# A change to a kernel

A Trainium2 kernel in raw Bass. Each change is traced through the code before it is run; then its result is given, and at the end why.

## The inputs

From the reference program:

~~~python
D_MODEL = 1024
BATCH = 1
SEQ = 1024
DEPTH = 1
DEC_BATCH = 8
DEC_SEQ = 8
PAST_LEN = 8192
PAGE_SIZE = 128
HEAD_DIM = 64
N_HEADS_A = D_MODEL // 128
WIDTH_A = N_HEADS_A * HEAD_DIM
WIDTH_B = D_MODEL - WIDTH_A
MIX_WIDTH = WIDTH_A + WIDTH_B
DILATED_BRANCHES = ((128, 1), (512, 4), (2048, 16))
WIN_MAX = 2048
CONV_WIDTH = 31
D_FF = 2816
N_MEM = 256
N_HEADS_X = 4
HEAD_DIM_X = D_MODEL // N_HEADS_X
EPS = 1e-6
kernel_name = 'hybrid_dilated_conformer_decoder_step'
_drawn_inputs = setup_inputs
def setup_inputs(seed: int = 0) -> dict:
    key = jax.random.key(seed)
    ks = iter(jax.random.split(key, 48))
    nrm = lambda shape, scale: jax.random.normal(next(ks), shape, jnp.float32) * scale
    gain = lambda shape: 1.0 + nrm(shape, 0.02)
    w_buf = min(WIN_MAX, PAST_LEN)
    L = DEPTH
    return {
        'x_prompt': nrm((BATCH, SEQ, D_MODEL), 1.0),
        'x_sample': nrm((DEC_BATCH, DEC_SEQ, D_MODEL), 1.0),
        'mem_prompt': nrm((BATCH, N_MEM, D_MODEL), 1.0),
        'cache_win_k': nrm((L, DEC_BATCH, w_buf, N_HEADS_A, HEAD_DIM), 1.0),
        'cache_win_v': nrm((L, DEC_BATCH, w_buf, N_HEADS_A, HEAD_DIM), 1.0),
        'cache_conv': nrm((L, DEC_BATCH, CONV_WIDTH - 1, WIDTH_B), 0.5),
        'cache_mem_k': nrm((L, DEC_BATCH, N_MEM, N_HEADS_X, HEAD_DIM_X), 1.0),
        'cache_mem_v': nrm((L, DEC_BATCH, N_MEM, N_HEADS_X, HEAD_DIM_X), 1.0),
        'ffn1_norm': gain((L, D_MODEL)),
        'ffn1_gate': nrm((L, D_MODEL, D_FF), D_MODEL ** -0.5),
        'ffn1_up': nrm((L, D_MODEL, D_FF), D_MODEL ** -0.5),
        'ffn1_down': nrm((L, D_FF, D_MODEL), D_FF ** -0.5),
        'mix_norm': gain((L, D_MODEL)),
        'w_in': nrm((L, D_MODEL, 3 * WIDTH_A + 2 * WIDTH_B), D_MODEL ** -0.5),
        'conv_w': nrm((L, CONV_WIDTH, WIDTH_B), CONV_WIDTH ** -0.5),
        'conv_b': nrm((L, WIDTH_B), 0.02),
        'conv_ln_g': gain((L, WIDTH_B)),
        'conv_ln_b': nrm((L, WIDTH_B), 0.02),
        'w_out': nrm((L, MIX_WIDTH, D_MODEL), MIX_WIDTH ** -0.5),
        'xattn_norm': gain((L, D_MODEL)),
        'mem_norm': gain((L, D_MODEL)),
        'w_cq': nrm((L, D_MODEL, N_HEADS_X * HEAD_DIM_X), D_MODEL ** -0.5),
        'w_ck': nrm((L, D_MODEL, N_HEADS_X * HEAD_DIM_X), D_MODEL ** -0.5),
        'w_cv': nrm((L, D_MODEL, N_HEADS_X * HEAD_DIM_X), D_MODEL ** -0.5),
        'w_co': nrm((L, N_HEADS_X * HEAD_DIM_X, D_MODEL), (N_HEADS_X * HEAD_DIM_X) ** -0.5),
        'ffn2_norm': gain((L, D_MODEL)),
        'ffn2_gate': nrm((L, D_MODEL, D_FF), D_MODEL ** -0.5),
        'ffn2_up': nrm((L, D_MODEL, D_FF), D_MODEL ** -0.5),
        'ffn2_down': nrm((L, D_FF, D_MODEL), D_FF ** -0.5),
        'final_norm': gain((D_MODEL,)),
    }
def setup_inputs(seed=0):
    import zlib
    import numpy as np
    out = dict(_drawn_inputs(seed))
    spreads = {}
    factors = {'ffn1_norm': 6.81,
     'mix_norm': 2.694,
     'conv_b': 3.682,
     'conv_ln_g': 50.52,
     'conv_ln_b': 59.304,
     'xattn_norm': 23.089,
     'mem_norm': 8.644,
     'ffn2_norm': 26.368,
     'final_norm': 25.104,
     'cache_win_k': 2.756,
     'cache_win_v': 3.339}
    for name, (base, spread) in spreads.items():
        noise = np.random.default_rng([zlib.crc32(name.encode()), seed]).standard_normal(out[name].shape)
        drawn = base * np.exp(spread * noise) if base else spread * noise
        out[name] = __import__('jax').numpy.asarray(drawn.astype(out[name].dtype))
    for name, factor in factors.items():
        out[name] = (out[name] * factor).astype(out[name].dtype)
    return out
~~~

## The kernel

This version passes the check below. Parts that the changes do not touch are left out, as marked.

~~~python
from collections import defaultdict
from contextlib import ExitStack
import concourse.bass as bass
import numpy as np
from concourse import mybir
F32 = mybir.dt.float32
F32R = mybir.dt.float32r
ALU = mybir.AluOpType
ACT = mybir.ActivationFunctionType
AX = mybir.AxisListType
P = 128
D = 1024
KT = D // P
SEQ, NB, TS = 1024, 8, 8
TSAMP = NB * TS
T = SEQ + TSAMP
CHUNKS = [(0, 384), (384, 384), (768, T - 768)]
NC = len(CHUNKS)
# ... lines 19 to 22 left out
CT = WA // P
CONVW = 31
PAD = CONVW - 1
NMEM, HX, HDX = 256, 4, 256
# ... lines 27 to 33 left out
QT = SEQ // P
MT = NMEM // P
SLOTS = 4
# ... lines 37 to 48 left out
def prompt_bias():
    part = np.arange(P)
# ... lines 51 to 57 left out
def sample_bias():
    part = np.arange(P)
# ... lines 60 to 62 left out
    pos = np.concatenate([blocks, np.broadcast_to(WBUF + np.arange(TS), (2, TS))], axis=1)
    d = WBUF + np.arange(TS)[None, :, None] - pos[:, None, :]
# ... lines 65 to 68 left out
    return b.reshape(2 * H * TS, NKEY).astype(np.float32)
def decoder_layer(nc, I, O):
    ctx = ExitStack()
    def sem(name):
        return ctx.enter_context(nc.semaphore(name))
    def alloc(stack, name, shape, dt=F32):
        return stack.enter_context(nc.sbuf_tensor(name, shape, dt))
    z = nc.dram_tensor("z_scratch", (20 * P, T), F32).ap()
    zx = nc.dram_tensor("zx_scratch", (KT * P, T), F32).ap()
    mix = nc.dram_tensor("mix_scratch", (KT * P, T), F32).ap()
    mixx = nc.dram_tensor("mixx_scratch", (KT * P, T), F32).ap()
    mkT = nc.dram_tensor("mkT_scratch", (KT * P, NMEM), F32).ap()
    x = alloc(ctx, "x", [P, KT, T])
    raw = alloc(ctx, "raw", [P, 2, KT, P])
    wh = alloc(ctx, "wh", [P, SLOTS, KT, P], F32R)
    wl = alloc(ctx, "wl", [P, SLOTS, KT, P], F32R)
    ident = alloc(ctx, "ident", [P, P])
    ones = alloc(ctx, "ones", [P, P])
    vecs = alloc(ctx, "vecs", [P, 60])
    taps = alloc(ctx, "taps", [P, CT, CONVW])
# ... lines 89 to 95 stand in the diff
        with ExitStack() as f:
            bh = alloc(f, "bh", [P, 2, KT, P], F32R)
            bl = alloc(f, "bl", [P, 2, KT, P], F32R)
            hidh = alloc(f, "hidh", [P, 2, T], F32R)
            hidl = alloc(f, "hidl", [P, 2, T], F32R)
            sg = alloc(f, "sg", [P, 2, 384])
            ht = alloc(f, "ht", [P, 2, 384])
            sq = alloc(f, "sq", [P, 4, 384])
            tb = alloc(f, "tb", [P, 3, 384])
            rs = alloc(f, "rs", [P, NC, 384])
        with ExitStack() as f:
# ... lines 107 to 111 left out
            taps_in = alloc(f, "taps_in", [CONVW, WA])
            cc_in = alloc(f, "cc_in", [4 * PAD, 2, WA])
# ... lines 114 to 117 left out
            vvT = xin[:, 0:2].rearrange("p a (k n) -> p (a k) n", n=NMEM)
        with ExitStack() as f:
            stage = alloc(f, "stage", [P, 2, T])
        with ExitStack() as f:
            mixin = alloc(f, "mixin", [P, NC, KT, 384])
        with ExitStack() as f:
            ytok = alloc(f, "ytok", [P, 2, D])
# ... lines 125 to 133 stand in the diff
        ucs = alloc(g, "ucs", [4 * PAD, 3, WA])
        mrs = alloc(g, "mrs", [P, NC, 384])
        mu = alloc(g, "mu", [P, NC, 384])
    early.close()
    ahead = ExitStack()
    sbias = alloc(ahead, "sbias", [P, NKEY])
    Qall = alloc(ahead, "Qall", [P, CT, TSAMP])
    Kall = alloc(ahead, "Kall", [P, CT, TSAMP])
    Kw = [alloc(ahead, "Kw0", [P, OB + RB, WA])]
    with ExitStack() as g:
        qT = alloc(g, "qT", [P, 2, SEQ])
        kTp = alloc(g, "kTp", [P, 2, SEQ])
        vT = alloc(g, "vT", [P, 2, SEQ])
        pb = alloc(g, "pb", [P, 2, 2, BW])
        qs = alloc(g, "qs", [P, 2, SEQ])
        kc = alloc(g, "kc", [P, 2, SEQ])
        vc = alloc(g, "vc", [P, 2, SEQ])
# ... lines 151 to 155 left out
        oT = alloc(g, "oT", [P, 2, SEQ])
        stat = alloc(g, "stat", [P, 4, 3, 2])
        O2 = alloc(g, "O2", [P, 2, 2, HD])
        ks = alloc(g, "ks", [P, 2, CT, TSAMP])
        kvs = alloc(g, "kvs", [TSAMP, 2, WA])
# ... lines 161 to 192 left out
    ps = ctx.enter_context(nc.psum_tensor("ps", [P, 8, 512], F32))
# ... lines 194 to 197 left out
    unit_done = sem("unit_done")
# ... lines 199 to 201 left out
    OUT = O
    W = {n: I[n].rearrange("o (k p) n -> p (o k) n", p=P) for n in
         ("ffn1_gate", "ffn1_up", "ffn2_gate", "ffn2_up", "w_in", "w_out", "w_cq", "w_ck", "w_cv", "w_co")}
    DOWN = {n: I[n].rearrange("o f n -> (o f) n") for n in ("ffn1_down", "ffn2_down")}
    plan = [("w_ck", 8), ("w_cv", 8), ("ffn1", 6 * FG), ("w_in", 20), ("w_out", 8), ("w_cq", 8), ("w_co", 8),
            ("ffn2", 6 * FG)]
    UNIT, COL, ROW = {}, {}, {}
    u = c = r = 0
    for n, k in plan:
        UNIT[n], COL[n], ROW[n] = u, c, r
# ... lines 212 to 214 left out
    class Sems:
        def __init__(self, tag, shared=None, base=None):
            self.tag, self.made, self.base = tag, {} if shared is None else shared, defaultdict(int, base or {})
        def __getitem__(self, n):
            if n not in self.made:
                self.made[n] = sem(f"{self.tag}_{n}")
            return self.made[n]
    S = {n: Sems(n) for n in ("st", "mk", "conv", "pa", "sa", "xa", "xs")}
    def of_norm(nc_, split=True):
        return {"sq": KT * nc_, "summed": KT * nc_, "var": nc_, "std": nc_, "rstd": nc_,
                "t": KT * nc_ * split, "hi": KT * nc_ * split, "h": KT * nc_}
    def of_proj(n, stored):
        return {"part": 2 * n, "free": 3 * n} | {f"st{w}": 8 * stored for w in range(2)}
    of_split = {"hi": NC * KT, "h": NC * KT, "in0": 16, "in1": 16, "in2": 16}
    of_ffn = {"gate": 4 * FG, "up": 4 * FG, "prod": 6 * FG, "res": NC * KT * FG, "sg": 6 * FG, "hhi": 6 * FG,
              "hid": 6 * FG, "down": (NC * KT - 1) * FG}
# ... lines 231 to 237 stand in the diff
        for name, v in adds.items():
            base[name] += v
    block = ctx.enter_context(nc.Block())
    x_tok = I["x_prompt"].rearrange("b t d -> (b t) d")
    xs_tok = I["x_sample"].rearrange("b t d -> (b t) d")
    mem_tok = I["mem_prompt"].rearrange("b t d -> (b t) d")
    rows = [("ffn1_norm", G_FFN1, 8), ("mix_norm", G_MIX, 8), ("xattn_norm", G_X, 8), ("mem_norm", G_MEM, 8),
            ("ffn2_norm", G_FFN2, 8), ("final_norm", G_FIN, 8), ("conv_b", V_CB, 4), ("conv_ln_g", V_LG, 4),
            ("conv_ln_b", V_LB, 4)]
# ... lines 247 to 255 left out
    WN, WP = len(wsteps), len(wsteps) // 2
# ... lines 257 to 266 left out
    def turns(n):
        p, t = wsteps[n]
        own = [("p", h, 0) for h in range(2)]
        early = {WP - 3: [("f", 1, 0), ("f", 1, 1)], WP - 2: [("v", 1, 0), ("v", 1, 1)],
# ... lines 271 to 305 left out
    def _(sp):
        def load_unit(parity, split_needed, src, dst=None):
            sp.wait_ge(w_split, split_needed)
            sp.dma_start(raw[:, parity] if dst is None else dst, src).then_inc(raw_full[parity], 16)
        def ffn_loads(name):
            u0 = UNIT[name]
            gate, up, down = W[f"{name}_gate"], W[f"{name}_up"], DOWN[f"{name}_down"]
            with sp.Fori(0, FG) as i:
                for j in range(6):
                    if j < 4:
                        src = (gate, up)[j % 2][:, :, bass.ds(i * (2 * P) + (j // 2) * P, P)]
                        dst = None
                    else:
                        src = down[bass.ds(i * (2 * P) + (j - 4) * P, P), :]
                        dst = raw[:, j % 2].rearrange("p k n -> p (k n)")
# ... lines 321 to 342 left out
        L, Z = S["load"], S["st"]
        def load_tile(m):
# ... lines 345 to 351 left out
            src = mem_tok[m * P:m * P + n, :] if m < MT else x_tok[t * P:t * P + n, :] if t < QT else xs_tok
            sp.dma_start(xin[0:n, m % 3, :], src).then_inc(L[f"in{m % 3}"], 16)
# ... lines 354 to 357 left out
        for name, c0, n in rows:
# ... lines 359 to 365 left out
        sp.dma_start(cc_in[:], cache_conv).then_inc(S["conv"]["cc_in"], 16)
# ... lines 367 to 375 left out
        with sp.Fori(0, H // 4) as i:
            for p in range(2):
                sp.wait_ge(A["s_full"], i * WN + WP * (p + 1))
                for dst, r0 in ((vT, 2 * CT), (kTp, CT), (qT, 0)):
                    sp.dma_start(dst[:, p], z[bass.ds(i * (2 * P) + (r0 + p) * P, P), 0:SEQ]).then_inc(A[f"in{p}"], 16)
# ... lines 381 to 385 left out
        sp.dma_start(sbias[:], I["sample_bias"]).then_inc(B["bias"], 16)
        for dst, r0 in ((Qall, 0), (Kall, CT)):
            sp.dma_start(dst[:], z[r0 * P:(r0 + CT) * P, SEQ:T].rearrange("(k p) t -> p k t", p=P)
                         ).then_inc(B["qk_in"], 16)
        def load_rows(dst, n, b, done):
            c = win_c[n][bass.ds(b, 1), :, :].rearrange("b w e -> (b w) e")
            old = c[0:OLD, :].rearrange("(n g s) e -> g s n e", g=16, s=16)[:, 0:8]
            for n_ in range(OB):
                sp.dma_start(dst[:, n_, :], old[:, :, n_]).then_inc(done, 16)
            sp.dma_start(dst[:, OB:OB + RB, :], c[OLD:WBUF, :].rearrange("(p r) e -> p r e", r=RB)).then_inc(done, 16)
        def load_keys(b, slot):
            load_rows(Kw[slot], "k", b, B[f"k{slot}"])
        def load_values(b, slot, row):
            sp.wait_ge(B["v_used"], b + 1)
            load_rows(Vw[:, slot], "v", b, B[f"v{slot}"])
            sp.dma_start(Vn[:, slot], win_s["v"][bass.ds(row, TS), :]).then_inc(B[f"v{slot}"], 16)
# ... lines 402 to 408 left out
        sp.wait_ge(B["s_full"], NB)
# ... lines 410 to 417 left out
        X = S["xa"]
# ... lines 419 to 430 left out
        sp.dma_start(cq[:], zx[:, SEQ:T].rearrange("(k p) t -> p k t", p=P)).then_inc(Y["q_in"], 16)
        with sp.Fori(0, 2) as i:
# ... lines 433 to 437 left out
            sp.dma_start(cV[:].rearrange("p b j e -> p b (j e)"),
                         mem_c["v"][bass.ds(i * 4, 4)].rearrange("b p j e -> p b (j e)")).then_inc(Y["v"], 16)
# ... lines 440 to 445 left out
        yp = OUT["y_prompt"].rearrange("b t d -> (b t) d")
        for t in range(QT + 1):
            n = P if t < QT else TSAMP
            sp.wait_ge(F["tok"], F.base["tok"] + 2 * (t + 1))
            dst = yp[t * P:t * P + n, :] if t < QT else OUT["y_sample"].rearrange("b t d -> (b t) d")
            sp.dma_start(dst, ytok[0:n, t % 2, :]).then_inc(F[f"out{t % 2}"], 16)
# ... lines 452 to 454 left out
    def _(pool):
# ... lines 456 to 486 left out
        def sort_classes():
            A = S["pa"]
            with pool.Fori(0, H // 4) as i:
                for p in range(2):
# ... lines 491 to 494 left out
                    for src, dst in ((kTp, kc), (vT, vc)):
                        if p == 0 and dst is vc:
                            pool.wait_ge(phase_end, 3 * 4)
                        pool.tensor_copy(dst[:, p].rearrange("c (r s) -> c r s", r=DIL),
                                         src[:, p].rearrange("c (s r) -> c r s", r=DIL)).then_inc(A["sorted"], 1)
# ... lines 500 to 507 left out
    def _(pe):
# ... lines 509 to 572 left out
        L, Z, C, M = S["load"], S["st"], S["conv"], S["mk"]
# ... lines 574 to 610 left out
        def kv_tokens(j):
            src = (kvT, vvT)[j]
# ... lines 613 to 663 left out
        for c, (c0, n) in enumerate(CHUNKS):
# ... lines 665 to 667 left out
        for c, (c0, w) in enumerate(CHUNKS):
# ... lines 669 to 772 left out
        with pe.Fori(0, NB // SQ) as i:
# ... lines 774 to 778 left out
            def key_group(q, g):
# ... lines 780 to 782 left out
                bank = bank_of(key_job(q, g))
# ... lines 784 to 807 left out
            def probabilities(q, part):
# ... lines 809 to 811 left out
                bank = bank_of(j)
# ... lines 813 to 861 left out
        X = S["xa"]
# ... lines 863 to 952 left out
        for t in range(QT + 1):
            n = P if t < QT else TSAMP
            pe.wait_ge(F["h"], F.base["h"] + KT * ([c for c, (c0, w) in enumerate(CHUNKS) if t * P < c0 + w][0] + 1))
# ... lines 956 to 963 left out
    def _(act):
        def norm(s, chunks, src, sqt, rst, tbt, hit, split=True):
            for what, c, m in norm_order(len(chunks)):
                c0, n = chunks[c]
                if what == "sq":
# ... lines 969 to 971 left out
                    act.activation(sqt[:, j % 4, 0:n], src[:, m, c0:c0 + n], ACT.Square).then_inc(s["sq"], 1)
# ... lines 973 to 975 left out
                elif what == "tile" and split:
                    j = c * KT + m
                    act.wait_ge(s["t"], s.base["t"] + j + 1)
                    act.copy(hit[:, m, c0:c0 + n], tbt[:, j % 3, 0:n]).then_inc(s["hi"], 1)
        def ffn(name, s):
            c0_ = COL[name]
            with act.Fori(0, FG) as i:
                def silu(j):
# ... lines 984 to 987 left out
                    else:
                        act.wait_ge(unit_done, i * 4 + (SLOTS + c0_ + 2 * f + 1))
                    act.wait_ge(s["prod"], s.base["prod"] + i * 6 + (j + 1))
                    act.activation(sg[:, j % 2, 0:n], ps[:, 2 * (j % 2), 0:n], ACT.Silu).then_inc(s["sg"], 1)
                def hi(j):
                    f, c = divmod(j, NC)
                    c0, n = CHUNKS[c]
                    act.wait_ge(s["prod"], s.base["prod"] + i * 6 + (j + 3))
                    act.copy(hidh[:, f, c0:c0 + n], ht[:, j % 2, 0:n]).then_inc(s["hhi"], 1)
# ... lines 997 to 1001 left out
        def store_proj(name, s, stg, nunits, first, dst):
            with act.Fori(0, nunits // 4) as i:
                for w in range(4):
                    act.wait_ge(s[f"st{w % 2}"], s.base[f"st{w % 2}"] + i * 32 + 16 * (w // 2 + 1))
                    for c, (c0, n) in enumerate(CHUNKS):
                        j = w * NC + c
                        if c < NC - 1:
                            act.wait_ge(s["part"], s.base["part"] + i * 8 + (2 * (first + w) + c + 1))
                        else:
                            act.wait_ge(unit_done, i * 4 + (SLOTS + COL[name] + first + w + 1))
                        act.copy(stg[:, w % 2, c0:c0 + n], ps[:, j % 4, 0:n]).then_inc(s["free"], 1)
                    act.wait_ge(s["free"], s.base["free"] + i * 12 + (4 + NC * (first + w + 1)))
                    act.dma_start(dst[bass.ds(i * (4 * P) + w * P, P), :], stg[:, w % 2, :]
# ... lines 1015 to 1041 stand in the diff
                for k in range(KT):
                    act.copy(hh[:, k, c0:c0 + n], mixin[:, c, k, 0:n]).then_inc(s["hi"], 1)
        for w in range(2):
            act.sem_inc(S["nm"][f"st{w}"], 16)
        L, Z, M, N1 = S["load"], S["st"], S["mk"], S["n1"]
        def squares(m):
            n = tile_rows(m)
            act.wait_ge(L[f"in{m % 3}"], L.base[f"in{m % 3}"] + 16 * (m // 3 + 1))
# ... lines 1050 to 1055 left out
        def x_hi(j):
# ... lines 1057 to 1059 left out
            act.copy(hh[:, k, c0:c0 + n], tb1[:, j % 3, 0:n]).then_inc(N1["hi"], 1)
        def kv_out(u):
            act.wait_ge(unit_done, SLOTS + u + 1)
            if u == 8:
                act.wait_ge(L["xt"], L.base["xt"] + 2 * (QT + 1))
            act.copy((kvT, vvT)[u // 8][:, u % 8, :], ps[:, u % 4, 0:NMEM]).then_inc(M["kv_free"], 1)
# ... lines 1066 to 1068 left out
            if 4 <= u < 12:
                act.wait_ge(raw_full[u % 2], 16 * ((u + 4) // 2 + 1))
                act.wait_ge(w_hi, u + 4)
                act.copy(wh[:, u % 4], raw[:, u % 2]).then_inc(w_hi, 1)
        def kv_tokens(j):
            if j == 1:
                act.wait_ge(M["kvst"], 16)
            for g_ in range(4):
                t, h = divmod(g_, 2)
                act.wait_ge(M["tok_t"], 4 * j + g_ + 1)
                act.copy(kvtok[:, t, 512 * h:512 * h + 512], ps[:, 4 + g_ % 2, :]).then_inc(M["tok"], 1)
# ... lines 1080 to 1085 left out
        act.wait_ge(L["vecs"], L.base["vecs"] + 2)
        act.wait_ge(Z["mt"], 1)
        for k in range(KT):
            act.activation(mh[:, k, :], ps[:, k // 2, k % 2 * NMEM:(k % 2 + 1) * NMEM], ACT.Copy,
                           scale=vecs[:, G_MEM + k:G_MEM + k + 1]).then_inc(Z["mhi"], 1)
# ... lines 1091 to 1097 left out
        rest = list(range(2 * KT, 3 * KT))
# ... lines 1099 to 1101 left out
            rest = rest[2:]
            kv_out(u)
            if u == QT + 1:
                kv_tokens(0)
        kv_tokens(1)
        barrier(act, 1)
        ffn("ffn1", S["n1"])
        act.wait_ge(M["mkst"], 16)
# ... lines 1110 to 1117 stand in the diff
            act.wait_ge(C["ut"], k + 1)
            act.copy(ucs[0:PAD, 0, k * P:(k + 1) * P], ps[0:PAD, 4, 0:P]).then_inc(C["ucs"], 1)
            act.copy(ucs[:, 1:3, k * P:(k + 1) * P], ps[0:4 * PAD, 4, P:3 * P].rearrange("p (a c) -> p a c", a=2)
                     ).then_inc(C["ucs"], 1)
        act.wait_ge(C["ucs"], 2 * CT)
        act.dma_start(new_conv_p, ucs[0:PAD, 0, :]).then_inc(C["ucst"], 16)
        act.dma_start(new_conv_s, ucs[:, 1:3, :]).then_inc(C["ucst"], 16)
        for c, (c0, n) in enumerate(CHUNKS):
            for k in range(CT):
                act.wait_ge(C["xc"], c * CT + k + 1)
                act.activation(U[:, k, c0:c0 + n], ya[:, k, c0:c0 + n], ACT.Square).then_inc(C["sq"], 1)
        for c, (c0, w) in enumerate(CHUNKS):
            act.wait_ge(C["var"], c + 1)
# ... lines 1131 to 1140 stand in the diff
        A = S["pa"]
        act.sem_inc(A["t_free"], 2)
        act.sem_inc(A["kst"], 32)
        for a in range(2):
            act.wait_ge(A["tok_t"], a + 1)
            act.copy(kvs[:, a, :], ps[0:TSAMP, 6 + a, :]).then_inc(A["tok_e"], 1)
        act.wait_ge(A["tok_e"], 2)
        act.dma_start(win_s["k"], kvs[:, 0, :]).then_inc(A["tokst"], 16)
        act.dma_start(win_s["v"], kvs[:, 1, :]).then_inc(A["tokst"], 16)
        with act.Fori(0, H // 4) as i:
            tf = [0]
            def evac(dst):
                act.wait_ge(A["t_full"], i * WT + (tf[0] + 1))
                nb = dst.shape[1]
                act.copy(dst, ps[:, 4 + tf[0] % 2, 0:nb * P].rearrange("p (k c) -> p k c", c=P)
                         ).then_inc(A["t_free"], 1)
                tf[0] += 1
            def tokens(kind, p, half):
                if kind == "v" and half == 0:
                    act.wait_ge(A["kst"], i * 64 + (32 + 32 * p))
                dst = {"f": vfar[:, p], "v": vtok[:, p], "k": ktok}[kind]
                evac(dst[:, 4 * half:4 * half + 4, :])
                if half == 1 and kind != "f":
                    act.wait_ge(A["t_free"], i * WT + (tf[0] + 2))
                    act.dma_start(win_p[kind][:, :, bass.ds(i * (2 * P) + p * P, P)], dst[:]).then_inc(A["kst"], 16)
            def exp(n, h):
# ... lines 1167 to 1169 left out
                act.activation(Sb[:, n % 2, h, 0:w], Sb[:, n % 2, h, 0:w], ACT.Exp, bias=stat[:, n % 4, 0, h:h + 1],
                               scale=-1.0, accum_out=stat[:, n % 4, 1, h:h + 1]).then_inc(A["e"], 1)
            def store(p):
                act.wait_ge(A["o_free"], i * WN + (2 + WP * (p + 1)))
                act.dma_start(mix[bass.ds(i * (2 * P) + p * P, P), 0:SEQ], oT[:, p]).then_inc(A[f"ost{p}"], 16)
# ... lines 1175 to 1200 left out
        with act.Fori(0, NB // SQ) as i:
            def key_evac(q, g):
# ... lines 1203 to 1205 left out
                act.copy(Kc[:, g % 6, 0:w], ps[:, 0, 0:w]).then_inc(B["t_freea"], 1)
# ... lines 1207 to 1210 left out
            def prob_evac(q):
                act.wait_ge(B["t_full"], i * SJ + (prob_job(q) + 1))
                act.copy(PTs[:, 0:4, :], ps[:, 0, :].rearrange("p (k c) -> p k c", c=P)).then_inc(B["t_freea"], 1)
            def value_evac(q):
                act.wait_ge(B["v_used"], i * SQ + (q + 3))
                act.copy(OV[:], ps[:, 6, :]).then_inc(B["ov"], 1)
# ... lines 1217 to 1229 left out
        act.wait_ge(B["o_free"], 1 + 2 * NB)
# ... lines 1231 to 1239 left out
        X = S["xa"]
        act.sem_inc(X["t_free"], 2)
        act.sem_inc(X["e"], 2)
        with act.Fori(0, HX // 2) as i:
            def xexp(n):
                act.wait_ge(X["m"], i * XN + (n + 1))
                act.activation(Xb[:, n % 3, :], ps[:, n % 2, 0:NMEM], ACT.Exp, bias=xstat[:, n % 4, 1:2],
                               scale=HDX ** -0.5, accum_out=xstat[:, n % 4, 2:3]).then_inc(X["e"], 1)
# ... lines 1248 to 1267 left out
        with act.Fori(0, 2) as i:
# ... lines 1269 to 1277 left out
            act.copy(cPT[:], ps[:, 3, 0:2 * P].rearrange("p (k c) -> p k c", c=P)).then_inc(Y["pt"], 1)
            act.wait_ge(Y["o_full"], i + 2)
            act.copy(cO[:, 0:512], ps[:, 4, :]).then_inc(Y["ov"], 1)
# ... lines 1281 to 1293 left out
        norm(F, CHUNKS, x, sq, rs, tb, hh, split=False)
        for t in range(QT + 1):
            n = P if t < QT else TSAMP
            for h in range(2):
# ... lines 1298 to 1300 left out
                act.copy(ytok[0:n, t % 2, 512 * h:512 * h + 512], ps[0:n, (2 * t + h) % 4, :]).then_inc(F["tok"], 1)
    @block.vector
    def _(dve):
        def norm(s, chunks, src, sqt, rst, tbt, gain, hit, lot, split=True):
# ... lines 1305 to 1310 left out
            for what, c, m in norm_order(len(chunks)):
# ... lines 1312 to 1319 left out
                elif what == "tile":
# ... lines 1321 to 1325 left out
                    dve.scalar_tensor_tensor(out=out, in0=src[:, m, c0:c0 + n],
                                             scalar=vecs[:, gain + m:gain + m + 1], in1=rst[:, c, 0:n], op0=ALU.mult,
                                             op1=ALU.mult).then_inc(s[done], 1)
# ... lines 1329 to 1332 left out
        def ffn(name, s):
            c0_, r0_ = COL[name], ROW[name]
            with dve.Fori(0, FG) as i:
# ... lines 1336 to 1341 left out
                for j in range(2 * NC):
                    f, c = divmod(j, NC)
                    n = CHUNKS[c][1]
                    if c < NC - 1:
                        dve.wait_ge(s["up"], s.base["up"] + i * 4 + (2 * f + c + 1))
                    else:
                        dve.wait_ge(unit_done, i * 4 + (SLOTS + c0_ + 2 * f + 2))
                    dve.wait_ge(s["sg"], s.base["sg"] + i * 6 + (j + 1))
                    dve.wait_ge(s["hid"], s.base["hid"] + i * 6 + max(j, 1))
                    dve.tensor_tensor(ht[:, j % 2, 0:n], ps[:, 2 * (j % 2) + 1, 0:n], sg[:, j % 2, 0:n], ALU.mult
                                      ).then_inc(s["prod"], 1)
# ... lines 1353 to 1355 left out
                for j in range(NC * KT):
# ... lines 1357 to 1362 left out
                    dve.scalar_tensor_tensor(out=x[:, d, c0:c0 + n], in0=ps[:, 4 + j % 4, 0:n], scalar=0.5,
                                             in1=x[:, d, c0:c0 + n], op0=ALU.mult, op1=ALU.add
                                             ).then_inc(s["res"], 1)
# ... lines 1366 to 1371 left out
        def add_proj(name, s):
            split_input(s)
            with dve.Fori(0, 2) as i:
                for w in range(4):
                    for c, (c0, n) in enumerate(CHUNKS):
                        j = w * NC + c
                        if c < NC - 1:
                            dve.wait_ge(s["part"], s.base["part"] + i * 8 + (2 * w + c + 1))
                        else:
                            dve.wait_ge(unit_done, i * 4 + (SLOTS + COL[name] + w + 1))
                        xt = x[:, bass.ds(i * 4 + w, 1), c0:c0 + n]
                        dve.tensor_tensor(xt, ps[:, j % 4:j % 4 + 1, 0:n], xt, ALU.add).then_inc(s["free"], 1)
        dve.sem_inc(S["n1"]["prod"], 2)
        dve.sem_inc(S["n1"]["res"], 4)
        dve.sem_inc(S["n1"]["free"], 4)
        dve.sem_inc(S["n1"]["hid"], 1)
        L, Z, C, N1 = S["load"], S["st"], S["conv"], S["n1"]
# ... lines 1389 to 1411 left out
        def x_tile(j):
# ... lines 1413 to 1419 left out
            dve.scalar_tensor_tensor(out=tb1[:, j % 3, 0:n], in0=x[:, k, c0:c0 + n],
                                     scalar=vecs[:, G_FFN1 + k:G_FFN1 + k + 1], in1=ps[:, rs_bank(c), 0:n],
                                     op0=ALU.mult, op1=ALU.mult).then_inc(N1["t"], 1)
# ... lines 1423 to 1426 left out
        for m in range(MT):
            inverse(m)
            dve.tensor_scalar(xin[:, m, :], xin[:, m, :], tstat[:, 2, m:m + 1], None, ALU.mult
                              ).then_inc(Z["scaled"], 1)
        dve.wait_ge(L["vecs_t"], L.base["vecs_t"] + 1)
        dve.tensor_copy(vecs[:], ps[:, 7, 0:60]).then_inc(L["vecs"], 1)
        dve.tensor_copy(taps[:], ps[:, 7, 64:64 + CT * CONVW].rearrange("p (k t) -> p k t", t=CONVW)
                        ).then_inc(L["vecs"], 1)
        dve.wait_ge(L["vecs"], L.base["vecs"] + 2)
        for k in range(KT):
            dve.wait_ge(Z["mhi"], k - k % 2 + 2)
            dve.scalar_tensor_tensor(out=ml[:, k, :], in0=ps[:, k // 2, k % 2 * NMEM:(k % 2 + 1) * NMEM],
                                     scalar=vecs[:, G_MEM + k:G_MEM + k + 1], in1=mh[:, k, :].bitcast(F32),
                                     op0=ALU.mult, op1=ALU.subtract).then_inc(Z["mlo"], 1)
        for t in range(QT + 1):
# ... lines 1442 to 1446 left out
                dve.wait_ge(Z["spread"], t - 1)
            dve.tensor_scalar(diag[0:n, t % 2, 0:n], ident[0:n, 0:n], tstat[0:n, 2, m:m + 1], None, ALU.mult
                              ).then_inc(Z["diag"], 1)
            for j in tile_work(t):
                x_tile(j)
        for j in range(2 * KT, 3 * KT):
            x_tile(j)
# ... lines 1454 to 1461 stand in the diff
        barrier(dve, 2)
# ... lines 1463 to 1494 stand in the diff
            dve.tensor_scalar(mu[:, c, 0:n], ps[:, LNB[c], 0:n], 1.0 / WA, None, ALU.mult).then_inc(C["mu"], 1)
            dve.wait_ge(C["mu"], c + 1)
            for k in range(CT):
                dve.tensor_tensor(ya[:, k, c0:c0 + n], ya[:, k, c0:c0 + n], mu[:, c, 0:n], ALU.subtract
                                  ).then_inc(C["xc"], 1)
        dve.wait_ge(C["xc"], CT * NC)
        for c, (c0, n) in enumerate(CHUNKS):
            dve.wait_ge(C["summed"], c + 1)
            dve.tensor_scalar(mrs[:, c, 0:n], ps[:, LNB[c], 0:n], 1.0 / WA, EPS, ALU.mult, ALU.add
                              ).then_inc(C["var"], 1)
        for c, (c0, n) in enumerate(CHUNKS):
# ... lines 1506 to 1508 left out
            for k in range(CT):
                dve.scalar_tensor_tensor(out=ya[:, k, c0:c0 + n], in0=ya[:, k, c0:c0 + n],
                                         scalar=vecs[:, V_LG + k:V_LG + k + 1], in1=mrs[:, c, 0:n], op0=ALU.mult,
                                         op1=ALU.mult).then_inc(C["ln"], 1)
# ... lines 1513 to 1518 left out
        with dve.Fori(0, H // 4) as i:
            def mask(n, h):
# ... lines 1521 to 1527 left out
                dve.tensor_tensor_reduce(out=Sb[:, n % 2, h, 0:w], in0=ps[:, 2 * h + n % 2, 0:w],
                                         in1=pb[:, p, h, BW - w:BW],
                                         scale=-0.125, scalar=3.0e38, op0=ALU.add, op1=ALU.min,
# ... lines 1531 to 1564 left out
        dve.tensor_tensor(halves[:], ident[:, 0:64], ident[:, 64:P], ALU.add).then_inc(B["qz"], 1)
        dve.memset(Qc[:], 0.0).then_inc(B["qz"], 1)
        dve.wait_ge(B["qz"], 2)
        dve.wait_ge(B["bias"], 16)
        dve.wait_ge(B["qk_in"], 32)
        with dve.Fori(0, NB // SQ) as i:
            def queries(q):
# ... lines 1572 to 1574 left out
                for h in range(H):
                    rows_ = slice(64 * (h % 2), 64 * (h % 2) + 64)
                    dve.tensor_copy(Qc[rows_, :, h // 2, h * TS:(h + 1) * TS],
                                    Qall[rows_, h // 2, bass.ds(i * (SQ * TS) + q * TS, 2 * TS)]
                                    .rearrange("p (q t) -> p q t", t=TS)).then_inc(B["q"], 1)
# ... lines 1580 to 1584 left out
            def swap(dst, src, need):
                for half in range(2):
                    dve.tensor_copy(sstat[64 * half:64 * half + 64, dst:dst + 1],
                                    sstat[64 - 64 * half:128 - 64 * half, src:src + 1]).then_inc(B["mx"], 1)
# ... lines 1589 to 1599 left out
            def normalise(q):
                dve.wait_ge(B["e"], i * SQ + (q + 1))
                swap(4, 3, i * (4 * SQ) + (4 * q + 4))
                dve.tensor_tensor(sstat[:, 5:6], sstat[:, 3:4], sstat[:, 4:5], ALU.add).then_inc(B["d"], 1)
# ... lines 1604 to 1606 left out
                dve.tensor_scalar(Ss[:], Ss[:], sstat[:, 6:7], None, ALU.mult).then_inc(B["p"], 1)
            def output(q):
                dve.wait_ge(B["ot"], i * SQ + (q + 1))
                for hf in range(2):
                    rows_ = slice(64 * hf, 64 * hf + 64)
                    src = ps[rows_, 7, 0:CT * 80].rearrange("p (k c) -> p k c", c=80)[:, :, hf * TS:(hf + 1) * TS]
                    dve.tensor_copy(oS[rows_, :, bass.ds(i * SQ + q, 1), :].rearrange("p k o t -> p k (o t)"), src
                                    ).then_inc(B["o_free"], 1)
            def prob_evac(q):
                dve.wait_ge(B["t_full"], i * SJ + (prob_job(q) + 2))
                dve.tensor_copy(PTs[:, 4, :], ps[:, 1, 0:P])
                dve.tensor_copy(PTs[0:TS, HB, :], ps[0:TS, 1, P:2 * P]).then_inc(B["t_freed"], 1)
# ... lines 1619 to 1642 left out
        X = S["xa"]
# ... lines 1644 to 1646 left out
        with dve.Fori(0, HX // 2) as i:
            def xmax(n):
                dve.wait_ge(X["s_full"], i * XN + (n + 1))
                dve.tensor_reduce(xstat[:, n % 4, 0:1], ps[:, n % 2, 0:NMEM], AX.X, ALU.max).then_inc(X["mx"], 1)
# ... lines 1651 to 1683 left out
        with dve.Fori(0, 2) as i:
# ... lines 1685 to 1695 left out
            dve.tensor_reduce(cstat[:, 0:1], ps[:, 2, 0:NMEM], AX.X, ALU.max).then_inc(Y["mx"], 1)
            dve.wait_ge(Y["mx"], i + 1)
            dve.tensor_scalar(cstat[:, 1:2], cstat[:, 0:1], -(HDX ** -0.5), None, ALU.mult).then_inc(Y["m"], 1)
# ... lines 1699 to 1701 left out
            dve.tensor_scalar(cS[:], cS[:], cstat[:, 3:4], None, ALU.mult).then_inc(Y["p"], 1)
# ... lines 1703 to 1705 left out
            for h in range(HX):
                src = ps[:, 6 + h // 2, (h % 2) * 2 * P:(h % 2 + 1) * 2 * P].rearrange("p (k b c) -> p k b c", k=2, b=4)
# ... lines 1708 to 1716 left out
        norm(F, CHUNKS, x, sq, rs, tb, G_FIN, hh, hl, split=False)
# ... lines 1718 to 1743 left out
~~~

## The check

Each version is built for the chip and then run in the instruction-level simulator with its race detector on. The run must end, and the outputs must be finite and agree with the reference within bounds. A version can fail by a data race, a semaphore race, a deadlock, NaN or inf, wrong values, a read of memory that it has not written, or a refusal by the build. The simulator fills memory that was never written with NaN and refuses most reads of bytes that still belong to an earlier tile.

## Change 1, to the kernel above

~~~diff
--- before.py
+++ after.py
@@ -89,7 +89,7 @@
     G_FFN1, G_MIX, G_X, G_MEM, G_FFN2, G_FIN = (8 * j for j in range(6))
     V_CB, V_LG, V_LB = 48, 52, 56
     early = ExitStack()
-    Us = alloc(early, "Us", [P, CT, NB, PAD + TS])
+    Us = alloc(early, "Us", [P, CT, PAD + TS, NB])
     with ExitStack() as g:
         hh = alloc(g, "hh", [P, KT, T], F32R)
         hl = alloc(g, "hl", [P, KT, T], F32R)
@@ -125,9 +125,12 @@
         with ExitStack() as f:
             U = alloc(f, "U", [P, CT, T])
             ya = alloc(f, "ya", [P, CT, T])
-            sq3 = alloc(f, "sq3", [P, 4, 384])
-            tb3 = alloc(f, "tb3", [P, 3, 384])
-            rs3 = alloc(f, "rs3", [P, NC, 384])
+            work3 = alloc(f, "work3", [P, 21, 192])
+            flat3 = work3[:].rearrange("p a n -> p (a n)")
+            sq3, tb3, rs3 = (flat3[:, a * 384:b * 384].rearrange("p (a n) -> p a n", n=384)
+                             for a, b in ((0, 4), (4, 7), (7, 10)))
+            prod = flat3[:, 0:2 * SEQ].rearrange("p (a n) -> p a n", n=SEQ)
+            tapped = flat3[:, 2 * SEQ:2 * SEQ + CONVW * TSAMP].rearrange("p (t n) -> p t n", t=CONVW)
             stage3 = alloc(f, "stage3", [P, 2, T])
     with ExitStack() as g:
         cct = alloc(g, "cct", [P, CT, 2, 4 * PAD])
@@ -231,7 +234,8 @@
     of_tiles = {"t": NC * KT, "hi": NC * KT, "h": NC * KT}
     shared, base = {}, defaultdict(int)
     for n, adds in (("load", {"in0": 64, "in1": 64, "in2": 48, "xt": 2 * (QT + 1)}), ("n1", of_tiles | of_ffn),
-                    ("nm", of_norm(NC) | of_proj(20, 12)), ("so", of_split | of_proj(8, 0)),
+                    ("nm", of_norm(NC) | of_proj(20, 12)),
+                    ("cp", {"prod": CT * (CONVW - 1), "t": CT, "res": 2 * CT}), ("so", of_split | of_proj(8, 0)),
                     ("nx", of_norm(NC) | of_proj(8, 8)), ("sc", of_split | of_proj(8, 0)),
                     ("n2", of_norm(NC) | of_ffn), ("fin", of_norm(NC, False))):
         S[n] = Sems("g", shared, base)
@@ -1015,27 +1019,51 @@
                                   ).then_inc(s[f"st{w % 2}"], 16)
             for w in range(2):
                 act.wait_ge(s[f"st{w}"], s.base[f"st{w}"] + 8 * nunits + 16)
-        def gate_units(s):
-            C = S["conv"]
-            with act.Fori(0, CT // 2) as i:
-                for w in range(4):
-                    k = bass.ds(i * 2 + w // 2, 1)
-                    for c, (c0, n) in enumerate(CHUNKS):
-                        bank = (w * NC + c) % 4
-                        if c < NC - 1:
-                            act.wait_ge(s["part"], s.base["part"] + i * 8 + (2 * w + c + 1))
-                        else:
-                            act.wait_ge(unit_done, i * 4 + (SLOTS + COL["w_in"] + w + 1))
-                        if w % 2:
-                            act.activation(ya[:, k, c0:c0 + n], ps[:, bank:bank + 1, 0:n], ACT.Sigmoid
-                                           ).then_inc(s["free"], 1)
-                            continue
-                        np_ = min(n, SEQ - c0)
-                        cp = act.copy(U[:, k, PAD + c0:PAD + c0 + np_], ps[:, bank:bank + 1, 0:np_])
-                        if np_ < n:
-                            cp = act.copy(Us[:, k, :, PAD:PAD + TS],
-                                          ps[:, bank:bank + 1, np_:n].rearrange("p o (b t) -> p o b t", t=TS))
-                        cp.then_inc(s["free"], 1)
+        def project_in(s):
+            C, V, todo = S["conv"], S["cp"], [(k, t) for k in range(CT) for t in range(1, CONVW)]
+            def gate_unit(w, c, bank):
+                k, (c0, n) = w // 2, CHUNKS[c]
+                if w % 2:
+                    act.activation(ya[:, k, c0:c0 + n], ps[:, bank, 0:n], ACT.Sigmoid).then_inc(s["free"], 1)
+                    return
+                np_ = min(n, SEQ - c0)
+                cp = act.copy(U[:, k, PAD + c0:PAD + c0 + np_], ps[:, bank, 0:np_])
+                if np_ < n:
+                    cp = act.copy(Us[:, k, PAD:PAD + TS, :], ps[:, bank, np_:n].rearrange("p (b t) -> p t b", t=TS))
+                cp.then_inc(s["free"], 1)
+            def stored_unit(m, c, bank):
+                st, (c0, n) = s[f"st{m % 2}"], CHUNKS[c]
+                if c == 0:
+                    act.wait_ge(st, s.base[f"st{m % 2}"] + 16 * (m // 2 + 1))
+                act.copy(stage3[:, m % 2, c0:c0 + n], ps[:, bank, 0:n]).then_inc(s["free"], 1)
+                if c == NC - 1:
+                    act.wait_ge(s["free"], s.base["free"] + 4 + NC * (2 * CT + m + 1))
+                    act.dma_start(z[m * P:(m + 1) * P, :], stage3[:, m % 2, :]).then_inc(st, 16)
+            def product(k, t):
+                act.wait_ge(C["glu"], 2 * k + 2)
+                j = k * (CONVW - 1) + t - 1
+                if j >= 2:
+                    act.wait_ge(C["tap"], k * CONVW + t - 1 if t > 2 else k * CONVW - 2 + t)
+                act.activation(prod[:, j % 2, :], U[:, k, t:t + SEQ], ACT.Copy, scale=taps[:, k, t:t + 1]
+                               ).then_inc(V["prod"], 1)
+            made = 0
+            for w in range(5 * CT):
+                for c in range(NC):
+                    slot = w * NC + c
+                    if c < NC - 1:
+                        act.wait_ge(s["part"], s.base["part"] + 2 * w + c + 1)
+                    else:
+                        act.wait_ge(unit_done, SLOTS + COL["w_in"] + w + 1)
+                    if w < 2 * CT:
+                        gate_unit(w, c, slot % 4)
+                    else:
+                        stored_unit(w - 2 * CT, c, slot % 4)
+                    due = max(0, (slot - 2 * NC + 1) * 12 // 5)
+                    while made < min(due, len(todo)):
+                        product(*todo[made])
+                        made += 1
+            for w in range(2):
+                act.wait_ge(s[f"st{w}"], s.base[f"st{w}"] + 8 * 3 * CT + 16)
         def split_input(s):
             for c, (c0, n) in enumerate(CHUNKS):
                 act.wait_ge(s[f"in{c}"], s.base[f"in{c}"] + 16)
@@ -1110,8 +1138,7 @@
         act.wait_ge(M["kvst"], 32)
         barrier(act, 2)
         norm(S["nm"], CHUNKS, x, sq3, rs3, tb3, hh)
-        gate_units(S["nm"])
-        store_proj("w_in", S["nm"], stage3, 3 * CT, 2 * CT, z)
+        project_in(S["nm"])
         barrier(act, 3)
         C = S["conv"]
         for k in range(CT):
@@ -1131,10 +1158,12 @@
             act.activation(mrs[:, c, 0:w], mrs[:, c, 0:w], ACT.Sqrt).then_inc(C["std"], 1)
         for k in range(CT):
             act.wait_ge(C["ln"], CT * (NC - 1) + k + 1)
-            act.activation(ya[:, k, :], ya[:, k, :], ACT.Silu, bias=vecs[:, V_LB + k:V_LB + k + 1]
-                           ).then_inc(C["ob"], 1)
+            act.activation(U[:, k, 0:SEQ], ya[:, k, 0:SEQ], ACT.Silu, bias=vecs[:, V_LB + k:V_LB + k + 1])
+            act.activation(U[:, k, SEQ:T].rearrange("p (b t) -> p t b", t=TS),
+                           ya[:, k, SEQ:T].rearrange("p (t b) -> p t b", b=NB), ACT.Silu,
+                           bias=vecs[:, V_LB + k:V_LB + k + 1]).then_inc(C["ob"], 1)
         act.wait_ge(C["ob"], CT)
-        act.dma_start(mix[CT * P:KT * P, :].rearrange("(k p) t -> p k t", p=P), ya[:]).then_inc(C["obst"], 16)
+        act.dma_start(mix[CT * P:KT * P, :].rearrange("(k p) t -> p k t", p=P), U[:]).then_inc(C["obst"], 16)
         act.wait_ge(C["obst"], 16)
         act.wait_ge(C["ucst"], 32)
         barrier(act, 4)
@@ -1454,8 +1483,8 @@
             if j == 2 * KT + 3:
                 dve.wait_ge(C["cct"], 1)
                 for k in range(CT):
-                    dve.tensor_copy(Us[:, k, :, 0:PAD], ps[:, 4 + k // 2, (k % 2) * 240:(k % 2) * 240 + 240]
-                                    .rearrange("p (b t) -> p b t", t=PAD)).then_inc(C["us"], 1)
+                    dve.tensor_copy(Us[:, k, 0:PAD, :], ps[:, 4 + k // 2, (k % 2) * 240:(k % 2) * 240 + 240]
+                                    .rearrange("p (b t) -> p t b", t=PAD)).then_inc(C["us"], 1)
         x_lo(3 * KT - 1)
         barrier(dve, 1)
         ffn("ffn1", S["n1"])
@@ -1463,32 +1492,42 @@
         dve.memset(U[:, :, 0:PAD], 0.0).then_inc(C["us"], 1)
         norm(S["nm"], CHUNKS, x, sq3, rs3, tb3, G_MIX, hh, hl)
         dve.wait_ge(C["us"], CT + 1)
-        with dve.Fori(0, CT) as i:
-            dve.wait_ge(S["nm"]["free"], i * (2 * NC) + (S["nm"].base["free"] + 4 + 2 * NC))
-            k = bass.ds(i, 1)
+        V = S["cp"]
+        def gated(k):
+            dve.wait_ge(S["nm"]["free"], k * (2 * NC) + (S["nm"].base["free"] + 4 + 2 * NC))
             dve.tensor_tensor(U[:, k, PAD:PAD + SEQ], U[:, k, PAD:PAD + SEQ], ya[:, k, 0:SEQ], ALU.mult
                               ).then_inc(C["glu"], 1)
-            dve.tensor_tensor(Us[:, k, :, PAD:PAD + TS], Us[:, k, :, PAD:PAD + TS],
-                              ya[:, k, SEQ:T].rearrange("p o (b t) -> p o b t", t=TS), ALU.mult
+            dve.tensor_tensor(Us[:, k, PAD:PAD + TS, :], Us[:, k, PAD:PAD + TS, :],
+                              ya[:, k, SEQ:T].rearrange("p (b t) -> p t b", t=TS), ALU.mult
                               ).then_inc(C["glu"], 1)
-            dve.wait_ge(C["glu"], i * 2 + 2)
-            for t in range(CONVW):
-                up = U[:, bass.ds(i, 1), t:t + SEQ].rearrange("p o t -> p (o t)")
-                us = Us[:, bass.ds(i, 1), :, t:t + TS].rearrange("p o b t -> p (o b) t")
-                yp = ya[:, bass.ds(i, 1), 0:SEQ].rearrange("p o t -> p (o t)")
-                ys = ya[:, bass.ds(i, 1), SEQ:T].rearrange("p o (b t) -> p (o b) t", t=TS)
-                w = taps[:, bass.ds(i, 1), t:t + 1].rearrange("p o t -> p (o t)")
-                for q, (src, dst) in enumerate(((up, yp), (us, ys))):
-                    if t == 0:
-                        dve.tensor_scalar(dst, src, w, vecs[:, bass.ds(i + V_CB, 1)], ALU.mult, ALU.add
-                                          ).then_inc(C["tap"], 1)
-                    else:
-                        dve.wait_ge(C["tap"], i * (2 * CONVW) + (2 * t - 1 + q))
-                        dve.scalar_tensor_tensor(out=dst, in0=src, scalar=w, in1=dst, op0=ALU.mult, op1=ALU.add
-                                                 ).then_inc(C["tap"], 1)
+        def sample_conv(k):
+            row = Us[:, k, 0:TS, :]
+            windows = bass.AP(row.tensor, row.offset, [list(row.ap[0]), [NB, CONVW], [1, TSAMP]])
+            weights = taps[:, k, :].unsqueeze(2).to_broadcast([P, CONVW, TSAMP])
+            if k >= 1:
+                dve.wait_ge(V["res"], V.base["res"] + 4 + 2 * k)
+            dve.tensor_tensor(tapped, windows, weights, ALU.mult).then_inc(V["t"], 1)
+            dve.wait_ge(V["t"], V.base["t"] + k + 1)
+            dve.tensor_reduce(ya[:, k, SEQ:T], tapped.rearrange("p t n -> p n t"), AX.X, ALU.add).then_inc(V["res"], 1)
+            dve.wait_ge(V["res"], V.base["res"] + 4 + 2 * k + 1)
+            dve.tensor_scalar(ya[:, k, SEQ:T], ya[:, k, SEQ:T], vecs[:, V_CB + k:V_CB + k + 1], None, ALU.add
+                              ).then_inc(V["res"], 1)
+        gated(0)
+        for k in range(CT):
+            dve.wait_ge(C["glu"], 2 * k + 2)
+            dve.tensor_scalar(ya[:, k, 0:SEQ], U[:, k, 0:SEQ], taps[:, k, 0:1], vecs[:, V_CB + k:V_CB + k + 1],
+                              ALU.mult, ALU.add).then_inc(C["tap"], 1)
+            for t in range(1, CONVW):
+                j = k * (CONVW - 1) + t - 1
+                dve.wait_ge(V["prod"], V.base["prod"] + 2 + j + 1)
+                dve.wait_ge(C["tap"], k * CONVW + t)
+                dve.tensor_tensor(ya[:, k, 0:SEQ], ya[:, k, 0:SEQ], prod[:, j % 2, :], ALU.add).then_inc(C["tap"], 1)
+            if k + 1 < CT:
+                gated(k + 1)
+            sample_conv(k)
         barrier(dve, 3)
         for k in range(CT):
-            dve.tensor_copy(cct[:, k].rearrange("p a (b t) -> p (a b) t", t=PAD), Us[:, k, :, TS:PAD + TS]
+            dve.tensor_copy(cct[:, k].rearrange("p a (b t) -> p t (a b)", t=PAD), Us[:, k, TS:PAD + TS, :]
                             ).then_inc(C["ug"], 1)
         for c, (c0, n) in enumerate(CHUNKS):
             dve.wait_ge(C["mean"], c + 1)
~~~

### Trace

1. The diff, hunk by hunk.
   - `Us` becomes `[P, CT, PAD + TS, NB]`, the same size as before.
   - `sq3`, `tb3` and `rs3` become views of `work3 [P, 21, 192]`, joined by the views `prod` and `tapped`.
   - A semaphore phase `cp` adds 120 to `prod`, 4 to `t` and 8 to `res`.
   - `gate_units` and the `w_in` call of `store_proj` become the unrolled `project_in`, which also makes tap products on ScalarE.
   - The final Silu writes `U`, and the DMA to `mix` reads `U`.
   - The `Us` seed copy is transposed.
   - The VectorE convolution is rewritten, with `C["tap"]` counted 31 per `k`.
   - The `cct` copy is transposed.

2. Space. `work3` holds 4032 floats, 16128 bytes; the three old tensors held 3840, 15360 bytes.
   - Outer tensors: x 34816, raw 8192, wh and wl 32768, ident and ones 1024, vecs 240, taps 496. Sum 77536.
   - `Us` 4864 gives 82400, and `hh` with `hl` (69632) gives 152032.
   - `U` and `ya` 34816, `work3` 16128, `stage3` 8704 give 211680.
   - Usable space is about 208 KiB by the Trainium skill's SBUF page. Rounding vecs and taps up to 32 bytes gives 211712. It fits with about 1,100 bytes to spare.

3. Do the views of `work3` collide while live? In floats, `sq3` is 0..1536, `tb3` 1536..2688, `rs3` 2688..3840, `prod` 0..2048 and `tapped` 2048..4032 (31*64 = 1984). So `prod` lies on `sq3` and part of `tb3`, and `tapped` on `tb3` and `rs3`.
   - ScalarE's first product waits `C["glu"]` >= 2. VectorE issues that after its whole norm, and VectorE is strict FIFO by the skill's PSUM page, so its `tb3` reads are over.
   - The PE's reads of `sq3` precede the norm output that the projection needs, and ScalarE has already waited for the projection's `part`.
   - `tapped` is written after `nm.free` showed ScalarE past its norm copies.
   All three reuses are ordered.

4. The product ring. Product `(k,t)` has j = 30k+t-1 and slot j%2.
   - For j >= 2 it must follow the add of j-2. After the add of `(k,t')`, tap is 31k+t'+1.
   - t=3, k=0: the wait is 2, and `(0,1)` leaves 2.
   - t=1, k=1: the wait is 31-2+1 = 30, and `(0,29)` leaves 30.
   - t=2, k=1: 31, and `(0,30)` leaves 31.
   - t=30, k=3: 93+29 = 122, and `(3,28)` leaves 122.
   On VectorE the add waits tap >= 31k+t for its in-place operand, and the product count for its other input. Every write is closed.

5. Semaphore bases. `prod` got a start of 2 from `dve.sem_inc(S["n1"]["prod"], 2)`, so after ffn1 it stands at base+2. The wait `V.base["prod"] + 2 + j + 1` is the product's own increment.
   - `res` starts 4 high. Each `sample_conv` adds 2, waiting base+4+2k before it and base+4+2k+1 in the middle; total 8 = 2*CT.
   - `t` has no offset; four increments, wait base+k+1.
   - `n2` and `nx` take the enlarged bases.
   - Could a norm wait on `t` be met by a convolution increment? ScalarE passes all its norm waits before it evacuates units, and `sample_conv` needs those evacuations.

6. Can `project_in` deadlock? ScalarE evacuates slots 0..59 in order; `due = (slot-5)*12//5`.
   - Slot 6: due 2, products `(0,1)` and `(0,2)`. `gated(0)` needs slots 0..5, done.
   - j=30 falls at slot 18 (due 31); `gated(1)` needs slots 0..11 and tap loop 0, all of whose products are issued earlier.
   - j=90 falls at slot 43 (due 91); `gated(3)` needs 24 slots.
   - Slot 59: due 129, capped at 120, so none is left over.
   VectorE's `gated(k+1)` follows only products earlier in ScalarE's order. No cycle appears.

7. Projection and store arithmetic. `part` is 2w+c+1, `unit_done` SLOTS+COL+w+1 and the bank slot%4; the old per-four form agrees because 12 slots are a multiple of 4. The `st` wait 16*(m//2+1) equals the old i*32+16*(w//2+1), and the end value 8*12+16 = 112 is unchanged. The DMA wait on `free` covers all three copies.

8. The sample convolution. `Us[k]` has 38*8 = 304 elements. `windows` reads t*8+n, and its largest index is 30*8+63 = 303, inside the row. Column n is token*8+batch.
   - `weights` repeats taps with step 0; `tensor_tensor` takes three 3-D patterns.
   - The reduce over the innermost 31 gives 64 columns, written to `ya[SEQ:T]` in (t b) order, after `gated(k)` has read the gates there in (b t) order.
   - The PSUM copy into `Us` takes 320-256 = 64 columns and permutes them into [8,8]; the gating view permutes likewise.
   - The seed copy writes rows 0..29 from [b,t], and rows 30..37 come from ScalarE. Every element is written before `windows` reads it.

9. The layer norm works column by column, so (t b) order does no harm. The last Silu maps `ya` t*8+b to `U` b*8+t, restoring the order. `cct` merges a (step 120) with b (step 30, count 4), which is legal, and `Us[:, k, TS:PAD+TS, :]` holds the last 30 tokens.

10. Is `U` free for the Silu output? It held squares that the PE read. Silu waits `ln` of the last chunk, which follows `var` and `summed` for all chunks. Its first activation has no increment, but the second on the same FIFO queue has one, and `ob` >= CT precedes the DMA.

11. Does a later buffer land on `U` while it is still live? `U` begins near byte 152064. With NKEY about 648 and OB+RB about 10, inferred, `kc` ends at or below that for a BW up to 512, and `vc` crosses it. The `vc` copy waits `phase_end` 3*4, which reads as three engines times four barriers, and barrier 4 follows `obst`. `Square` already kept `U` live after barrier 3, so the overlap would have mattered before too.

12. Does another engine wait on the old total of `tap` (248, now 124)? The PE lines before the mean matmuls are left out. No printed line outside the rewritten code waits on `tap`, and none shows the barrier's body, so this stays a residual risk.

13. Weighing. The riskiest new access is ScalarE writing `prod` over `sq3` and `tb3`, closed by `act.wait_ge(C["glu"], 2 * k + 2)` and by the tap wait. The tight space sum closes with about 1,100 bytes. No printed line leads to a fault; the unseen PE wait is the chief doubt. A pass is expected.

Verdict before the run: it passes the check (chance of passing: 79 in 100).

### Result

The version passed the check. It also gave the right result on a Trainium2 chip.

## Why change 1 passed

A near version failed with a data race:

~~~text
RaceCondition: Single-core race (core 0)
WRITE(work3) without proper synchronization with prior op READ(work3) which is DVE instruction #568, but this WRITE is only synchronized with DVE instructions through #567.
Prior Instruction I-9558 : DVE TensorTensor wait:S[conv_tap]>=1 out=[dt.float32@ya_set:[[4352, 128], [1, 1024]]] in=[dt.float32@ya_set:[[4352, 128], [1, 1024]], dt.float32@work3_set:[[4032, 128], [1, 1024]]] op=AluOpType.add  update:S[conv_tap]++1
[cut]
~~~

From that version to this one:

~~~diff
--- before.py
+++ after.py
@@ -1044,5 +1044,5 @@
                 j = k * (CONVW - 1) + t - 1
                 if j >= 2:
-                    act.wait_ge(C["tap"], k * CONVW + t - 2 if t > 2 else k * CONVW - 2 + t)
+                    act.wait_ge(C["tap"], k * CONVW + t - 1 if t > 2 else k * CONVW - 2 + t)
                 act.activation(prod[:, j % 2, :], U[:, k, t:t + SEQ], ACT.Copy, scale=taps[:, k, t:t + 1]
                                ).then_inc(V["prod"], 1)
~~~

The easiest place to break is the two-slot `prod` ring. ScalarE writes `prod[:, j % 2, :]`, and VectorE reads it in the add for `j`. Product `j` may overwrite its slot only after the add for `j - 2` has finished. That add, at tap `t - 2`, leaves `C["tap"]` at `k * CONVW + t - 1`, because the tensor_scalar at t = 0 contributes the first count. `act.wait_ge(C["tap"], k * CONVW + t - 1 if t > 2 else k * CONVW - 2 + t)` waits for exactly that value. For t of 1 or 2 the previous add lies in the preceding `k`, and the second branch gives 30 and 31 at k = 1, again exact.

The near version waited for `k * CONVW + t - 2`. At k = 0, t = 3 that is 1, which the tensor_scalar alone supplies. The message's prior instruction is the VectorE add that itself waits `S[conv_tap]>=1`, hence the add of tap 1, reading `work3`. The unnamed write is likely the product of tap 3 (j = 2, slot 0). "Only synchronized ... through #567" likely means the tensor_scalar, with the add as #568. The rule, that a writer must be synchronized with the last reader's completion, comes from the code's counts and from the message.

The trace in hindsight. The forecast was right. Step 4 decided it: its values 2, 30, 31 and 122 recount exactly against the adds of `j - 2`. Step 5 is false in "Each `sample_conv` adds 2, waiting base+4+2k before it": `if k >= 1` skips that wait at k = 0, where no earlier `tapped` exists; the total of 8 still holds. Step 2's 211712 bytes recount, as do step 6's 2, 31, 91 and 129. Step 11 rested on inferred sizes and a guessed meaning of `phase_end`; step 3's PE reads of `sq3` and step 12's waits on `tap` rested on left-out lines. The pass settles those doubts for the simulator, and the chip run gave the right result.

To carry over. When one engine fills a small ring that another drains, compute the semaphore value left by the reader of the slot being reused, including any initial instruction that also counts, and check that the writer's wait reaches that value in the middle and at each wrap to the next outer index.
